# A transformer block with mLSTM and MoBA branches and a squared-ReLU MLP

A Trainium2 kernel in raw Bass, and a series of changes to it. Each change is traced through the code, then its result is given.

SP streams weight blocks from HBM into four `raw` slots; ACT copies each half slot into `w_hi` and DVE writes the remainder into `w_lo`, both four-deep rings. PE multiplies the high and low parts into PSUM banks, and ACT and DVE empty those banks for the branches, the output projection, the up projection and the down projection. The MLP runs in two passes `f`, each with eight up blocks followed by four down column blocks, of two weight blocks each, that `add_down` adds into `rows`. Ordering between engines is by explicit semaphores: `hi_made`, `lo_made` and `w_used` pace the weight ring, while counters such as `kept`, `up_read` and `down_read` tell PE that a bank has been read. SP stores each finished piece of `rows` after waiting on `down_read`.

## The inputs

The reference program's inputs, by name, type and shape:

~~~text
x: float32 [1, 256, 2048]
norm_mix: float32 [1, 2048]
w_in: float32 [1, 2048, 10248]
b_if: float32 [1, 8]
norm_h_mlstm: float32 [1, 1024]
norm_q_moba: float32 [1, 128]
norm_k_moba: float32 [1, 128]
w_branch_a: float32 [1, 1024, 2048]
w_branch_b: float32 [1, 1024, 2048]
w_out: float32 [1, 2048, 2048]
norm_mlp: float32 [1, 2048]
w_up: float32 [1, 2048, 8192]
w_down: float32 [1, 8192, 2048]
~~~

## The kernel

This version passes the check below. Parts that the changes do not touch are left out, as marked.

~~~python
from contextlib import ExitStack
import concourse.bass as bass
from concourse import mybir
P = 128
S, D, FF = 256, 2048, 8192
M = S // P
NA, DK, DV = 4, 128, 256
NB, DH = 8, 128
L = 128
CAP = 15.0
EPS = 1e-6
N = 512
KT = D // P
KL = 4
KH = 2
RAW = 4
RING = 4
IF = 2 * NA
IF_COL = 2 * NA * DK + 2 * NA * DV
B_COL = IF_COL + IF
G_COL = B_COL + 3 * NB * DH
W_IN_COLS = [B_COL + N * i for i in range(6)] + [N * i for i in range(6)]
N_WIN = len(W_IN_COLS)
NN = D // N
B_BRANCH = N_WIN
B_OUT = B_BRANCH + 3 * NN
B_UP = B_OUT + NN
FB = 16
MASKED = 30000.0
FAR = 1.0e30
# ... lines 31 to 33 left out
ALU = mybir.AluOpType
ACT = mybir.ActivationFunctionType
AX = mybir.AxisListType.X
QK_BLOCKS = [0, 1, 2, 3, 6, 7]
P_IF_SUM, P_IF_ADD, P_IF_ROWS, P_IF_COLS = 9, 14, 25, 48
H_IF = 43
def p_moba(h):
    return 46 + 4 * h
def p_mlstm(h):
    return 80 + 4 * h
def p_sv(h):
    return 94 + 3 * h
P_HA = 112
VW = DV + 2
OA = NA * VW
def build(nc, x, norm_mix, w_in, b_if, norm_h, norm_q, norm_k, w_a, w_b, w_out, norm_mlp, w_up, w_down, out):
# ... lines 50 to 57 left out
    with ExitStack() as ctx:
        def sb(name, shape, dt=F32):
            return ctx.enter_context(nc.sbuf_tensor(name, shape, dt))
        def sem(name):
            return ctx.enter_context(nc.semaphore(name))
# ... lines 63 to 67 left out
        with nc.sbuf_tensor("attn", [P, 8192], F32) as attn:
# ... lines 69 to 76 left out
        rows = sb("rows", [P, M, OA + NA * DV])
        va = rows[:, :, 0:OA].rearrange("p m (h c) -> p m h c", c=VW)
        oa = rows[:, :, OA:OA + NA * DV]
        qTa = sb("qTa", [P, NA, S])
        kTa = sb("kTa", [P, NA, S])
        gate = sb("gate", [P, 2, M, N])
        gate_f = gate[:, :, :, :].rearrange("p a m n -> p (a m n)")
        sq = gate_f[:, 0:1024]
        e_t = gate_f[:, 0:768].rearrange("p (b c) -> p b c", b=2)
        up_pos = gate_f[:, 0:1024]
        up_sq = gate_f[:, 1024:2048]
        prob = sb("prob", [P, 2, 384])
        probT = sb("probT", [P, 2, 384])
        prob_f = prob[:, :, :].rearrange("p b c -> p (b c)")
        probT_f = probT[:, :, :].rearrange("p b c -> p (b c)")
        ident = sb("ident", [P, P])
        dist = sb("dist", [P, 384])
        dist_i = prob[:, 0, :].bitcast(I32)
        late = sb("late", [P, P])
        pick = sb("pick", [P, NA, P], F32R)
# ... lines 97 to 101 left out
        G_MIX, G_MLP, G_H, G_Q, G_K = 0, 16, 32, 40, 41
# ... lines 103 to 133 left out
        ps = ctx.enter_context(nc.psum_tensor("ps", [P, 8, 512], F32))
        def banks(a, b):
            return ps[:, a:b, :].rearrange("p b c -> p (b c)")
        landed = [sem(f"landed{i}") for i in range(RAW)]
# ... lines 138 to 149 left out
        sc_made, low_made, p_made, p_scaled, p_turned, pt_kept, hb_made, hb_hi, hb_lo = (
            sem(s) for s in ("sc_made", "low_made", "p_made", "p_scaled", "p_turned", "pt_kept",
                             "hb_made", "hb_hi", "hb_lo"))
        st_made, arg_made, e_made, wt_made, sv_made, num_kept, den_kept, hr_in, hr_made, ha_made, ha_turned, ha_hi, \
            ha_lo = (sem(s) for s in ("st_made", "arg_made", "e_made", "wt_made", "sv_made", "num_kept", "den_kept",
                                      "hr_in", "hr_made", "ha_made", "ha_turned", "ha_hi", "ha_lo"))
        mg_made, mg_turned, mg_hi, mg_lo = (sem(s) for s in ("mg_made", "mg_turned", "mg_hi", "mg_lo"))
        xr_landed, x2_summed, x2_turned, x2_hi, x2_lo = (
            sem(s) for s in ("xr_landed", "x2_summed", "x2_turned", "x2_hi", "x2_lo"))
        up_read, up_squared, up_turned, up_hi, up_lo_made = (
            sem(s) for s in ("up_read", "up_squared", "up_turned", "up_hi", "up_lo_made"))
        down_m0 = sem("down_m0")
        down_read, stored = sem("down_read"), sem("stored")
        dve_step, pool_step = sem("dve_step"), sem("pool_step")
        block = ctx.enter_context(nc.Block())
        def hn(n):
            return 8 * (B_BRANCH + 3 * n)
        @block.sync
        def _(sp):
            def load(blk, k, src):
                if not isinstance(blk, int) or blk >= 1:
                    sp.wait_ge(lo_made, 8 * blk - 8 + 2 * k + 2)
                    if not isinstance(blk, int):
                        sp.sem_inc(slot_clear, 1)
                sp.dma_start(raw[:, k, :, :], src).then_inc(landed[k], 16)
            first = slice(W_IN_COLS[0], W_IN_COLS[0] + N)
            for k in range(8):
                c = slice(2 * P * k, 2 * P * k + 2 * P)
                sp.dma_start(rows[:, :, c], x_t[:, :, c]).then_inc(x_landed[k], 16)
                if k == 0:
                    sp.dma_start(raw[:, 0, 0:KH, :], w_in_t[:, 0:KH, first]).then_inc(first_landed, 16)
                if k == 1:
                    sp.dma_start(raw[:, 0, KH:KL, :], w_in_t[:, KH:KL, first]).then_inc(landed[0], 16)
                if k in (3, 5, 7):
                    load(0, k // 2, w_in_t[:, KL * (k // 2):KL * (k // 2) + KL, first])
            for b in range(1, N_WIN):
                for k in range(4):
                    load(b, k, w_in_t[:, KL * k:KL * k + KL, W_IN_COLS[b]:W_IN_COLS[b] + N])
            def branch_loads(n):
                blk = B_BRANCH + 3 * n
                for g in range(2):
                    for k in range(4):
                        load(blk + g, k, w_in_t[:, KL * k:KL * k + KL, bass.ds(G_COL + D * g + N * n, N)])
                for k in range(4):
                    w = w_b_t if k < 2 else w_a_t
                    load(blk + 2, k, w[:, KL * (k % 2):KL * (k % 2) + KL, bass.ds(N * n, N)])
            branch_loads(0)
            sp.wait_ge(ha_turned, 1)
            sp.dma_start(rows[:, :, 0:D], x_t).then_inc(xr_landed, 16)
            with sp.Fori(1, NN) as n:
                branch_loads(n)
            with sp.Fori(0, NN) as n:
                for k in range(4):
                    load(B_OUT + n, k, w_out_t[:, KL * k:KL * k + KL, bass.ds(N * n, N)])
            for f in range(2):
                with sp.Fori(0, 8) as j:
                    for k in range(4):
                        load(B_UP + FB * f + j, k, w_up_t[:, KL * k:KL * k + KL, bass.ds(4096 * f + N * j, N)])
                with sp.Fori(0, NN) as n:
                    for k in range(8):
                        load(B_UP + FB * f + 8 + 2 * n + k // 4, k % 4,
                             w_down_t[:, 32 * f + KL * k:32 * f + KL * k + KL, bass.ds(N * n, N)])
            for n in range(NN):
                for m in range(M):
                    sp.wait_ge(down_read, M * (NN + n) + m + 1)
                    sp.dma_start(out_t[:, m, N * n:N * n + N], rows[:, m, N * n:N * n + N]).then_inc(stored, 16)
            sp.wait_ge(stored, 16 * NN * M)
        @block.gpsimd
        def _(pool):
            steps = [0]
            def link(ins):
                steps[0] += 1
                ins.then_inc(pool_step, 1)
                pool.wait_ge(pool_step, steps[0])
            link(pool.memset(ident[:, :], 0.0))
            pool.affine_select(out=ident[:, :], in_=ident[:, :], compare_op=ALU.not_equal, fill=1.0, base=0,
                               pattern=[[-1, P]], channel_multiplier=1).then_inc(c_pool, 1)
            pool.memset(half_pow[:, :], -0.5)
            pool.memset(ones_r[:, :], 1.0)
            pool.memset(late[:, :], 0.0)
            pool.memset(pick[:, :, :].bitcast(F32), 0.0)
            link(pool.memset(add2[:, :], 0.0))
            pool.affine_select(out=late[:, :], in_=late[:, :], compare_op=ALU.is_ge, fill=MASKED, base=0,
                               pattern=[[1, P]], channel_multiplier=-1)
            link(pool.affine_select(out=pick[:, :, :], in_=pick[:, :, :], compare_op=ALU.not_equal, fill=1.0, base=0,
                                    pattern=[[-1, NA], [0, P]], channel_multiplier=1))
            pool.affine_select(out=pick[:, :, :], in_=pick[:, :, :], compare_op=ALU.not_equal, fill=1.0, base=-32,
                               pattern=[[-1, NA], [0, P]], channel_multiplier=1)
            link(pool.affine_select(out=add2[:, :], in_=add2[:, :], compare_op=ALU.not_equal, fill=1.0, base=0,
                                    pattern=[[-1, IF]], channel_multiplier=1))
            link(pool.affine_select(out=add2[:, :], in_=add2[:, :], compare_op=ALU.not_equal, fill=1.0, base=-IF,
                                    pattern=[[-1, IF]], channel_multiplier=1))
            pool.iota(dist_i[:, 0:128], pattern=[[-1, P]], base=0, channel_multiplier=1)
            pool.iota(dist_i[:, 128:256], pattern=[[-1, P]], base=P, channel_multiplier=1)
            link(pool.iota(dist_i[:, 256:384], pattern=[[-1, P]], base=0, channel_multiplier=1))
            link(pool.tensor_copy(dist[:, :], dist_i[:, :]))
            for c in (0, 256):
                last = pool.affine_select(out=dist[:, c:c + P], in_=dist[:, c:c + P], compare_op=ALU.is_ge, fill=FAR,
                                          base=0, pattern=[[-1, P]], channel_multiplier=1)
            last.then_inc(c_pool, 1)
            def inverse_rms(out_ap, sum_ap, count, done):
                link(pool.tensor_scalar(sum_ap, sum_ap, 1.0 / count, EPS, ALU.mult, ALU.add))
                w = sum_ap.shape[-1]
                pool.tensor_tensor(out_ap, sum_ap, half_pow[:, 0:w], ALU.pow).then_inc(done, 1)
            pool.wait_ge(x_summed, M)
            inverse_rms(rstd[:, :], x_ss[:, :], D, rstd_made)
            pool.wait_ge(x_turned, 8)
            pool.memset(va[:, :, :, DV:VW], 1.0).then_inc(ones_made, 1)
            for i in range(4):
                pool.wait_ge(ss_made, i + 1)
                if i >= 1:
                    pool.wait_ge(nat_scaled, i)
                inverse_rms(rms[:, :], ssq[:, :], DH, rms_made)
            pool.wait_ge(hr_in, 1)
            inverse_rms(h_rms[:, :, :].rearrange("p m h -> p (m h)"), num_ss[:, :, :].rearrange("p m h -> p (m h)"),
                        DV, hr_made)
        @block.scalar
        def _(act):
            act.dma_start(mix_rows[:, :], norm_mix[0].rearrange("(t p) -> t p", p=P)).then_inc(mix_landed, 16)
            def load_constants():
                act.dma_start(g_rows[0:16, :], norm_mlp[0].rearrange("(t p) -> t p", p=P)).then_inc(c_landed, 16)
                act.dma_start(g_rows[16:24, :], norm_h[0].rearrange("(t p) -> t p", p=P)).then_inc(c_landed, 16)
                act.dma_start(g_rows[24:25, :], norm_q).then_inc(c_landed, 16)
                act.dma_start(g_rows[25:26, :], norm_k).then_inc(c_landed, 16)
                act.dma_start(bias_i[:, :], b_if[0, 0:NA].rearrange("(h a) -> h a", a=1)).then_inc(c_landed, 16)
                act.dma_start(bias_f[:, :], b_if[0, NA:IF].rearrange("(h a) -> h a", a=1)).then_inc(c_landed, 16)
                act.dma_start(wif[:, :, :], w_in_t[:, :, IF_COL:IF_COL + IF]).then_inc(wif_landed, 16)
            def split_hi(blk, k):
                if isinstance(blk, int) and 8 * blk + k == 0:
                    act.wait_ge(first_landed, 16)
                else:
                    act.wait_ge(landed[k // 2], 16 * blk + 16)
                if not isinstance(blk, int) or 8 * blk + k >= RING:
                    act.wait_ge(w_used, 8 * blk + k - RING + 1)
                act.activation(w_hi[:, k % RING, :, :], raw[:, k // 2, KH * (k % 2):KH * (k % 2) + KH, :],
                               ACT.Copy).then_inc(hi_made, 1)
            def keep_rows(g, dst, func=ACT.Copy):
                act.wait_ge(w_used, 8 * g + 8)
                for m in range(M):
                    last = act.activation(dst[:, m, :], ps[:, 2 * (g % 2) + m, :], func, scale=rstd[:, m:m + 1])
                last.then_inc(kept[g % 2], 1)
# ... lines 291 to 315 left out
            def exps_mlstm(h):
                act.wait_ge(arg_made, h + 1)
                e = e_t[:, h % 2, :]
                diag = e.rearrange("p (b c) -> p b c", c=128)[:, 0:3:2, :]
                act.activation(diag, diag, ACT.Exp, scale=-1.0)
                act.activation(e[:, 128:256], ps[:, 4, 128:256], ACT.Exp, scale=-1.0,
                               bias=cols[:, 2, h:h + 1]).then_inc(e_made, 1)
# ... lines 323 to 412 left out
            def keep_gate(n, a):
                if not isinstance(n, int):
                    act.wait_ge((mg_turned, mg_made)[a], n)
                act.wait_ge(w_used, 8 * (B_BRANCH + 3 * n + a) + 8)
                for m in range(M):
                    last = act.activation(gate[:, a, m, :], ps[:, 2 * a + m, :], ACT.Sigmoid, scale=rstd[:, m:m + 1])
                last.then_inc(kept[a], 1)
            def merged_hi(n):
                act.wait_ge(mg_turned, n + 1)
                act.activation(merged[:, bass.ds(4 * n, 4), 0, :], banks(4, 6).rearrange("p (t c) -> p t c", t=4),
                               ACT.Copy).then_inc(mg_hi, 1)
# ... lines 424 to 458 left out
            for H in range(8 * B_OUT + 8, 8 * B_UP + 12):
                for i in range(NN):
                    if H == 8 * (B_OUT + i) + 13:
                        act.wait_ge(kept[i % 2], 15 + i // 2)
                        if i >= 1:
                            act.wait_ge(x2_summed, i)
# ... lines 465 to 476 left out
                split_hi(H // 8, H % 8)
            feats = [branch, merged]
            for f in range(2):
                blk0 = B_UP + FB * f
                for half in range(2):
                    feat = feats[half]
                    with act.Fori(0, 2) as jj:
                        for u in range(2):
                            j = 4 * half + 2 * jj + u
                            act.wait_ge(w_used, 8 * (blk0 + j) + 8)
                            act.activation(up_pos, banks(4 + 2 * u, 6 + 2 * u), ACT.Relu).then_inc(up_read, 1)
                            for i in range(12, 20):
                                if i == 13:
                                    act.wait_ge(up_read, 8 * f + j + 1)
                                    act.activation(up_sq, up_pos, ACT.Square).then_inc(up_squared, 1)
                                if i == 18:
                                    act.wait_ge(up_turned, 8 * f + j + 1)
                                    act.activation(feat[:, bass.ds(4 * (2 * jj + u), 4), 0, :],
                                                   banks(2 * u, 2 * u + 2).rearrange("p (t c) -> p t c", t=4),
                                                   ACT.Copy).then_inc(up_hi, 1)
                                split_hi(blk0 + j + i // 8, i % 8)
                with act.Fori(0, NN if f == 0 else 3) as n:
                    for i in range(12, 28):
                        split_hi(blk0 + 8 + 2 * n + i // 8, i % 8)
                if f == 1:
                    for k in range(4, 8):
                        split_hi(blk0 + 15, k)
        @block.vector
        def _(dve):
            steps = [0]
            def link(ins):
                steps[0] += 1
                ins.then_inc(dve_step, 1)
                dve.wait_ge(dve_step, steps[0])
            def split_lo(blk, k):
                dve.wait_ge(hi_made, 8 * blk + k + 1)
                dve.tensor_tensor(w_lo[:, k % RING, :, :], raw[:, k // 2, KH * (k % 2):KH * (k % 2) + KH, :],
                                  w_hi[:, k % RING, :, :].bitcast(F32), ALU.subtract).then_inc(lo_made, 1)
            def turned_lo(dst, tiles, b0, gain):
                for i, t in enumerate(tiles):
                    last = dve.scalar_tensor_tensor(
                        out=dst[:, t, 1, :], in0=ps[:, b0 + i // 2, S * (i % 2):S * (i % 2) + S],
                        scalar=g_col[:, gain + i:gain + i + 1], in1=dst[:, t, 0, :].bitcast(F32),
                        op0=ALU.mult, op1=ALU.subtract)
                return last
            def turn_blocks(dst, src, first, last, done=None):
                dst = dst.rearrange("p (t m c) -> p m t c", m=M, c=P)
                src = src.rearrange("p m (t c) -> p m t c", c=P)
                for block in range(first, last):
                    r, q = 32 * (block // 4), 32 * (block % 4)
                    turned = dve.transpose(dst[q:q + 32, :, :, r:r + 32], src[r:r + 32, :, :, q:q + 32])
                if done is not None:
                    turned.then_inc(done, 1)
            def if_rows():
                lo, hi = slice(0, L), slice(L, 2 * L)
                link(dve.scalar_tensor_tensor(out=lf[:, :], in0=gi[:, 1, :], scalar=0.0, in1=t_l[:, :],
                                              op0=ALU.min, op1=ALU.subtract))
                for c in (lo, hi):
                    link(dve.tensor_tensor_scan(bcum[:, c], ones_r[:, :], lf[:, c], 0.0, ALU.mult, ALU.add))
                link(dve.tensor_tensor(a_r[:, :], gi[:, 0, :], bcum[:, :], ALU.subtract))
            def if_max_rows():
                lo, hi = slice(0, L), slice(L, 2 * L)
                link(dve.tensor_tensor_scan(g_r[:, lo], a_r[:, lo], a_r[:, lo], 0.0, ALU.max, ALU.max))
                link(dve.tensor_scalar(lw_r[:, :], a_r[:, lo], bcum[:, L - 1:L], None, ALU.add))
                link(dve.tensor_tensor(m1[:, :], bcum[:, L - 1:L], g_r[:, L - 1:L], ALU.add))
                link(dve.tensor_tensor_scan(g_r[:, hi], a_r[:, hi], a_r[:, hi], m1[:, 0:1], ALU.max, ALU.max))
                link(dve.tensor_copy(g_parts[0:NA, :], g_r[:, :]))
                dve.tensor_tensor(g_parts[32:32 + NA, :], g_r[:, :], g_parts[0:NA, :].bitcast(F32), ALU.subtract)
                dve.tensor_tensor(m_r[:, :], bcum[:, :], g_r[:, :], ALU.add).then_inc(if_dve, 1)
            def jobs(H):
                if H == 8:
                    dve.wait_ge(g_turned, 2)
                    link(dve.tensor_copy(g_col[:, 16:42], ps[:, 3, 16:42]))
                    dve.tensor_scalar(g_col[:, G_Q:G_Q + 1], g_col[:, G_Q:G_Q + 1], DH ** -0.5, None,
                                      ALU.mult).then_inc(g_kept, 1)
                if H == 8:
                    dve.wait_ge(if_hi, 1)
                    w = wif2[:, 0:KT * 16].rearrange("p (t c) -> p t c", c=16)
                    dve.tensor_tensor(w[:, :, IF:16], wif[:, :, :], w[:, :, 0:IF].bitcast(F32),
                                      ALU.subtract).then_inc(if_lo, 1)
                for i in range(4):
                    n3 = nat[i % 2].rearrange("p m (h c) -> p (m h) c", c=DH)
                    if H == 8 * i + 14:
                        dve.wait_ge(kept[i % 2], i // 2 + 1)
                        dve.wait_ge(rms_made, i + 1)
                        dve.tensor_tensor(n3, n3, rms[:, :].unsqueeze(2).to_broadcast([P, 8, DH]),
                                          ALU.mult).then_inc(nat_scaled, 1)
                    if H == 8 * i + 15:
                        dve.wait_ge(nat_scaled, i + 1)
                        if i == 1:
                            dve.wait_ge(if_dve, 2)
                        if i == 2:
                            dve.wait_ge(qk_kept, 1)
                        if i == 3:
                            dve.wait_ge(qk_kept, 2)
                            dve.wait_ge(if_dve, 3)
                        turn_blocks(banks(4 + 2 * (i % 2), 6 + 2 * (i % 2)), nat[i % 2], 0, 8)
                    if H == 8 * i + 16:
                        turn_blocks(banks(4 + 2 * (i % 2), 6 + 2 * (i % 2)), nat[i % 2], 8, 16, qk_turned)
                    if H == 62 + 5 * i:
                        b = 6 + i // 2
                        dve.wait_ge(kept[b % 2], b // 2 + 1)
                        dve.wait_ge(qk_kept, 4 + i)
                        if i == 0:
                            dve.wait_ge(if_dve, 6)
                        turn_blocks(ps[:, 7, :], nat[b % 2][:, :, S * (i % 2):S * (i % 2) + S], 0, 8)
                    if H == 63 + 5 * i:
                        b = 6 + i // 2
                        turn_blocks(ps[:, 7, :], nat[b % 2][:, :, S * (i % 2):S * (i % 2) + S], 8, 16, qk_turned)
                if H == P_IF_ADD + 5:
                    dve.wait_ge(if_pe, 2)
                    dve.memset(g_parts.bitcast(F32), 0.0)
                    for m in range(M):
                        last = dve.tensor_scalar(if_nat[:, m, :], ps[:, 7, IF * m:IF * m + IF], rstd[:, m:m + 1], None,
                                                 ALU.mult)
                    last.then_inc(if_dve, 1)
                if H == P_IF_ROWS + 8:
                    dve.wait_ge(if_pe, 3)
                    for a, bias in enumerate((bias_i, bias_f)):
                        last = dve.tensor_scalar(gi[:, a, :], ps[0:NA, 7, S * a:S * a + S], bias[:, 0:1], 1.0 / CAP,
                                                 ALU.add, ALU.mult)
                    last.then_inc(if_dve, 1)
                if H == H_IF + 1:
                    dve.wait_ge(if_act, 2)
                    link(dve.tensor_scalar(gi[:, :, :], gi[:, :, :], CAP, None, ALU.mult))
                    dve.scalar_tensor_tensor(out=t_e[:, :], in0=gi[:, 1, :], scalar=-1.0, in1=gi[:, 1, :],
                                             op0=ALU.mult, op1=ALU.max).then_inc(if_dve, 1)
                if H == H_IF + 3:
                    dve.wait_ge(if_act, 4)
                    if_rows()
                if H == H_IF + 4:
                    if_max_rows()
                if H == P_IF_COLS + 5:
                    dve.wait_ge(if_pe, 4)
                    dve.tensor_copy(cols[:, :, :], ps[:, 7, 0:5 * NA].rearrange("p (a h) -> p a h", h=NA))\
                       .then_inc(if_dve, 1)
                for h in range(NB):
                    pr = prob[:, h % 2, :]
                    if H == p_moba(h) + 5:
                        dve.wait_ge(sc_made, h + 1)
                        if h == 0:
                            dve.wait_ge(c_pool, 2)
                        else:
# ... lines 620 to 625 left out
                    if H == p_moba(h) + 7:
# ... lines 627 to 629 left out
                        dve.tensor_scalar(pr[:, 128:384], pr[:, 128:384], psum_r[:, h % 2, 1:2], None,
                                          ALU.mult).then_inc(p_scaled, 1)
                    if H == p_moba(h) + 18:
                        dve.wait_ge(hb_hi, h + 1)
                        dve.tensor_tensor(branch[:, NB + h, 1, :], ps[:, 6, 0:S], branch[:, NB + h, 0, :].bitcast(F32),
                                          ALU.subtract).then_inc(hb_lo, 1)
                for h in range(NA):
                    e = e_t[:, h % 2, :]
                    if H == p_mlstm(h) + 5:
# ... lines 639 to 641 left out
                        dve.scalar_tensor_tensor(out=e[:, 256:384], in0=ps[:, 4, 128:256], scalar=cols[:, 1, h:h + 1],
                                                 in1=late[:, :], op0=ALU.subtract, op1=ALU.max).then_inc(arg_made, 1)
                    if H == p_mlstm(h) + 7:
                        dve.wait_ge(e_made, h + 1)
                        dve.tensor_tensor(wt[:, h, :], e, ps[:, 7, 0:384], ALU.mult).then_inc(wt_made, 1)
                    if H == p_sv(h) + 5:
                        dve.wait_ge(num_kept, h + 1)
                        dve.tensor_copy(den[:, :, h], ps[:, 5:7, DV:DV + 1].rearrange("p m c -> p (m c)"))\
                           .then_inc(den_kept, 1)
                if H == p_sv(NA - 1) + 6:
                    dve.wait_ge(if_act, 5)
                    dve.wait_ge(den_kept, NA)
                    link(dve.scalar_tensor_tensor(out=den[:, :, :], in0=den[:, :, :], scalar=-1.0, in1=den[:, :, :],
                                                  op0=ALU.mult, op1=ALU.max))
                    link(dve.tensor_tensor(den[:, :, :], den[:, :, :], floor[:, :, :], ALU.max))
                    link(dve.reciprocal(den_r[:, :, :], den[:, :, :]))
                    link(dve.tensor_tensor(num_ss[:, :, :], num_ss[:, :, :], den_r[:, :, :], ALU.mult))
                    dve.tensor_tensor(num_ss[:, :, :], num_ss[:, :, :], den_r[:, :, :], ALU.mult).then_inc(hr_in, 1)
                if H == p_sv(NA - 1) + 8:
                    dve.wait_ge(hr_made, 1)
# ... lines 662 to 671 left out
            def gated_b(n):
                dve.wait_ge(w_used, 8 * (B_BRANCH + 3 * n) + 20)
                dve.wait_ge(kept[1], 7 + 2 * n)
                for m in range(M):
                    last = dve.tensor_tensor(gate[:, 1, m, :], gate[:, 1, m, :], ps[:, m, :], ALU.mult)
                last.then_inc(kept[0], 1)
            def gated_a(n):
                dve.wait_ge(w_used, 8 * (B_BRANCH + 3 * n) + 24)
                for m in range(M):
                    last = dve.tensor_tensor(gate[:, 0, m, :], gate[:, 0, m, :], ps[:, 2 + m, :], ALU.mult)
                last.then_inc(kept[1], 1)
                dve.wait_ge(kept[0], 8 + 2 * n)
                dve.wait_ge(kept[1], 8 + 2 * n)
                dve.tensor_tensor(gate_f[:, 0:1024], gate_f[:, 0:1024], gate_f[:, 1024:2048],
                                  ALU.add).then_inc(mg_made, 1)
            def turn_merged(n, i):
                if i == 28:
                    dve.wait_ge(mg_made, n + 1)
                    turn_blocks(banks(4, 6), gate[:, 0, :, :], 0, 6)
                if i == 29:
                    turn_blocks(banks(4, 6), gate[:, 0, :, :], 6, 11)
                if i == 30:
                    turn_blocks(banks(4, 6), gate[:, 0, :, :], 11, 16, mg_turned)
            def merged_lo(n):
                dve.wait_ge(mg_hi, n + 1)
                mg = merged[:, bass.ds(4 * n, 4), :, :]
                dve.tensor_tensor(mg[:, :, 1, :], banks(4, 6).rearrange("p (t c) -> p t c", t=4),
                                  mg[:, :, 0, :].bitcast(F32), ALU.subtract).then_inc(mg_lo, 1)
            dve.memset(wif2[:, :].bitcast(F32), 0.0).then_inc(if_dve, 1)
            dve.wait_ge(g_turned, 1)
            dve.tensor_copy(g_col[:, 0:16], ps[:, 3, 0:16]).then_inc(g_kept, 1)
            dve.wait_ge(g_kept, 1)
            for k in range(8):
                dve.wait_ge(xh_made, k + 1)
                turned_lo(xT, (2 * k, 2 * k + 1), 4 + k % 4, G_MIX + 2 * k).then_inc(xl_made, 1)
                split_lo(0, k)
            for H in range(8, hn(1) + 8):
                jobs(H)
# ... lines 710 to 727 left out
            for H in range(8 * B_OUT + 8, 8 * B_UP + 12):
                for i in range(NN):
                    if H == 8 * (B_OUT + i) + 11:
                        dve.wait_ge(w_used, 8 * (B_OUT + i) + 8)
                        dve.wait_ge(xr_landed, 16)
                        for m in range(M):
                            r = rows[:, m, N * i:N * i + N]
                            last = dve.tensor_tensor(r, r, ps[:, 2 * (i % 2) + m, :], ALU.add)
                        last.then_inc(kept[i % 2], 1)
                    x2 = rows[:, :, N * i:N * i + N]
                    if H == 8 * (B_OUT + i) + 12:
                        dve.wait_ge(kept[i % 2], 15 + i // 2)
                        turn_blocks(banks(4, 6) if i < 3 else banks(0, 2), x2, 0, 8)
                    if H == 8 * (B_OUT + i) + 13:
                        turn_blocks(banks(4, 6) if i < 3 else banks(0, 2), x2, 8, 16, x2_turned)
                    if H == 8 * (B_OUT + i) + 14:
                        dve.wait_ge(x2_hi, i + 1)
                        turned_lo(xT, range(4 * i, 4 * i + 4), 4 if i < 3 else 0, G_MLP + 4 * i).then_inc(x2_lo, 1)
                if H == 8 * B_UP + 8:
                    dve.wait_ge(x2_summed, NN)
                    link(dve.tensor_reduce(x2_ms[:, :], x2_ss[:, :, :], AX, ALU.add))
                    link(dve.tensor_scalar(x2_ms[:, :], x2_ms[:, :], 1.0 / D, EPS, ALU.mult, ALU.add))
                    link(dve.reciprocal(x2_q[:, :], x2_ms[:, :]))
                split_lo(H // 8, H % 8)
            def add_down(f, n):
                for m in range(M):
                    if m == 0:
                        dve.wait_ge(down_m0, NN * f + n + 1)
                    else:
                        dve.wait_ge(w_used, 8 * (B_UP + FB * f + 8 + 2 * n) + 16)
                    r = rows[:, m, bass.ds(N * n, N)]
                    b = (4 + 2 * n) % 8 + m if isinstance(n, int) else 4 + 2 * n + m
                    dve.scalar_tensor_tensor(out=r, in0=ps[:, bass.ds(b, 1), :].rearrange("p a c -> p (a c)"),
                                             scalar=x2_q[:, m:m + 1], in1=r, op0=ALU.mult,
                                             op1=ALU.add).then_inc(down_read, 1)
            feats = [branch, merged]
            for f in range(2):
                blk0 = B_UP + FB * f
                for half in range(2):
                    feat = feats[half]
                    with dve.Fori(0, 2) as jj:
                        for u in range(2):
                            j = 4 * half + 2 * jj + u
                            turned = banks(2 * u, 2 * u + 2)
                            squared = up_sq.rearrange("p (m n) -> p m n", m=M)
                            for i in range(12, 20):
                                if i == 14:
                                    dve.wait_ge(up_squared, 8 * f + j + 1)
                                    turn_blocks(turned, squared, 0, 4)
                                if i == 15:
                                    turn_blocks(turned, squared, 4, 8)
                                if i == 16:
                                    turn_blocks(turned, squared, 8, 12)
                                if i == 17:
                                    turn_blocks(turned, squared, 12, 16, up_turned)
                                if i == 18:
                                    dve.wait_ge(up_hi, 8 * f + j + 1)
                                    ft = feat[:, bass.ds(4 * (2 * jj + u), 4), :, :]
                                    dve.tensor_tensor(ft[:, :, 1, :], turned.rearrange("p (t c) -> p t c", t=4),
                                                      ft[:, :, 0, :].bitcast(F32), ALU.subtract).then_inc(up_lo_made, 1)
                                split_lo(blk0 + j + i // 8, i % 8)
                def down_splits(first, last):
                    for i in range(first, last):
                        split_lo(blk0 + 8 + i // 8, i % 8)
                down_splits(12, 20)
                for n in range(NN):
                    add_down(f, n)
                    down_splits(20 + 16 * n, min(36 + 16 * n, 76 if f == 0 else 64))
        @block.tensor
        def _(pe):
            def half_rows(blk, k, b0, feat, t0, start=False, stop=False, first_done=None):
                pe.wait_ge(lo_made, 8 * blk + k + 1)
                for m in range(M):
                    for i in range(KH):
                        t, s = t0 + i, k % RING
                        hi = feat[:, t, 0, P * m:P * m + P]
                        lo = feat[:, t, 1, P * m:P * m + P]
                        first, end = start and i == 0, stop and i == KH - 1
                        o = ps[:, b0 + m, :] if isinstance(b0, int) else \
                            ps[:, bass.ds(b0 + m, 1), :].rearrange("p a c -> p (a c)")
                        pe.matmul(o, hi, w_hi[:, s, i, :], start=first, stop=False)
                        pe.matmul(o, hi, w_lo[:, s, i, :], start=False, stop=False)
                        last = pe.matmul(o, lo, w_hi[:, s, i, :], start=False, stop=end)
                    if m == 0 and first_done is not None:
                        last.then_inc(first_done, 1)
                last.then_inc(w_used, 1)
            def turn(dst_bank, col, src):
                r, c = src.shape
                return pe.transpose(ps[0:c, dst_bank, col:col + r], src, ident[0:r, 0:r])
            def turn_rows(b0, tiles, src, done):
                for i, t in enumerate(tiles):
                    for m in range(M):
                        last = turn(b0 + i // 2, S * (i % 2) + P * m, src[:, m, P * t:P * t + P])
                last.then_inc(done, 1)
            def turn_x(k):
                pe.wait_ge(x_landed[k], 16)
                if k >= 4:
                    pe.wait_ge(xl_made, k - 3)
                turn_rows(4 + k % 4, (2 * k, 2 * k + 1), rows, x_turned)
            def beside(p):
                if p == P_IF_SUM:
                    pe.wait_ge(if_lo, 1)
                    for t in range(KT):
                        last = pe.matmul(ps[:, 7, :], wif2[:, 16 * t:16 * t + P],
                                         xT[:, t, :, :].rearrange("p a c -> p (a c)"), start=t == 0, stop=t == KT - 1)
                    last.then_inc(if_pe, 1)
                if p == P_IF_ADD:
                    pe.wait_ge(if_act, 1)
                    pe.wait_ge(c_pool, 2)
                    for m in range(M):
                        for a in range(2):
                            last = pe.matmul(ps[:, 7, IF * m:IF * m + IF], if_raw[:, a, P * m:P * m + P], add2[:, :],
                                             start=a == 0, stop=a == 1)
                    last.then_inc(if_pe, 1)
                if p == P_IF_ROWS:
                    pe.wait_ge(if_dve, 2)
                    pe.wait_ge(qk_kept, 2)
                    for a in range(2):
                        for m in range(M):
                            last = turn(7, S * a + P * m, if_nat[:, m, NA * a:NA * a + NA])
                    last.then_inc(if_pe, 1)
                if p == P_IF_COLS:
                    pe.wait_ge(if_dve, 5)
                    pe.wait_ge(qk_kept, 4)
                    for i, r in enumerate((a_r[:, 0:L], a_r[:, L:S], lw_r[:, :], m_r[:, 0:L], m_r[:, L:S])):
                        last = turn(7, NA * i, r)
                    last.then_inc(if_pe, 1)
                for h in range(NB):
                    if p == p_moba(h):
# ... lines 857 to 881 left out
                for h in range(NA):
# ... lines 883 to 893 left out
                    if p == p_sv(h):
# ... lines 895 to 905 left out
                        pe.matmul(ps[:, 6, 0:VW], wt[:, h, 128:256], v0, start=True, stop=False)
                        pe.matmul(ps[:, 6, 0:VW], wt[:, h, 256:384], v1, start=False, stop=True).then_inc(sv_made, 1)
                if p == P_HA:
                    pe.wait_ge(ha_made, 1)
                    turn_rows(4, range(8), oa, ha_turned)
            pe.wait_ge(c_pool, 1)
            def keep_warm(n):
                for _ in range(n):
                    pe.matmul(ps[:, 2, 0:P], ident[:, :], ident[:, :], start=True, stop=True)
# ... lines 915 to 920 left out
            for b in range(N_WIN):
                if b >= 2:
                    pe.wait_ge(kept[b % 2], b // 2)
                elif b == 1:
                    pe.wait_ge(g_kept, 2)
# ... lines 926 to 936 left out
            def branch_block(n, after):
                blk = B_BRANCH + 3 * n
                for a in range(2):
                    pe.wait_ge(kept[a], 6 + 2 * n)
                    for k in range(8):
                        half_rows(blk + a, k, 2 * a, xT, 2 * k, start=k == 0, stop=k == 7)
                        after(8 * a + k)
                for k in range(8):
                    a = k // 4
                    if k % 4 == 0:
                        pe.wait_ge(kept[a], 7 + 2 * n)
                        if isinstance(n, int):
                            pe.wait_ge((hb_lo, ha_lo)[a], (NB, 1)[a])
# ... lines 950 to 954 left out
            for i in range(NN):
                pe.wait_ge(kept[i % 2], 14 + i // 2)
                for k in range(8):
                    if i == 0 and k % 2 == 0:
                        pe.wait_ge(mg_lo, k // 2 + 1)
                    half_rows(B_OUT + i, k, 2 * (i % 2), merged, 2 * k, start=k == 0, stop=k == 7)
            for f in range(2):
                blk0 = B_UP + FB * f
                for j in range(2):
                    if f == 1:
                        pe.wait_ge(down_read, M * (j + 1))
                    for k in range(8):
                        if f == 0 and j == 0 and k in (0, 6):
                            pe.wait_ge(x2_lo, 3 + k // 6)
                        half_rows(blk0 + j, k, 4 + 2 * j, xT, 2 * k, start=k == 0, stop=k == 7)
                with pe.Fori(1, 4) as jj:
                    for u in range(2):
                        pe.wait_ge(up_read, 8 * f + 2 * jj + u - 1)
                        for k in range(8):
                            half_rows(blk0 + 2 * jj + u, k, 4 + 2 * u, xT, 2 * k, start=k == 0, stop=k == 7)
                for pair in range(2):
                    pe.wait_ge(up_read, 8 * f + 7 + pair)
                    with pe.Fori(0, 2) as n:
                        for i in range(16):
                            if pair == 0 and i % 2 == 0:
                                pe.wait_ge(up_lo_made, 8 * f + i // 2 + 1)
                            half_rows(blk0 + 8 + 4 * pair + 2 * n + i // 8, i % 8, 4 * (1 - pair) + 2 * n,
                                      branch if i < 8 else merged, 2 * (i % 8), start=i == 0, stop=i == 15,
                                      first_done=down_m0 if i == 15 else None)
_INS = ['x', 'norm_mix', 'w_in', 'b_if', 'norm_h_mlstm', 'norm_q_moba', 'norm_k_moba', 'w_branch_a', 'w_branch_b',
        'w_out', 'norm_mlp', 'w_up', 'w_down']
_OUTS = [((1, S, D), 'float32')]
def kernel(**inputs):
# ... lines 988 to 993 left out
    for name in _INS:
        a = _np.ascontiguousarray(inputs[name])
        arrays[f"in_{name}_dram"] = a
        args.append(nc.dram_tensor(f"in_{name}_dram", a.shape, _mybir.dt.from_np(a.dtype), kind="ExternalInput").ap())
    for i, (shape, dtype) in enumerate(_OUTS):
        dt = _mybir.dt.from_np(_np.dtype(dtype))
        args.append(nc.dram_tensor(f"out_{i}_dram", shape, dt, kind="ExternalOutput").ap())
# ... lines 1001 to 1005 left out
~~~

## The check

Each version is built for the chip and then run in the instruction-level simulator with its race detector on. The run must end, and the outputs must be finite and agree with the reference within bounds. A version can fail by a data race (a PSUM bank conflict among them), a semaphore race, a deadlock, NaN or inf, wrong values, a read of memory that it has not written, or a refusal by the build. The simulator fills memory that was never written with NaN and refuses most reads of bytes that still belong to an earlier tile.

## Change 1, to the kernel above

~~~diff
--- before.py
+++ after.py
@@ -962,7 +962,10 @@
                 blk0 = B_UP + FB * f
                 for j in range(2):
                     if f == 1:
-                        pe.wait_ge(down_read, M * (j + 1))
+                        pe.wait_ge(down_read, M * 2 * (j + 1))
+                    elif j == 1:
+                        pe.wait_ge(kept[0], 16)
+                        pe.wait_ge(kept[1], 16)
                     for k in range(8):
                         if f == 0 and j == 0 and k in (0, 6):
                             pe.wait_ge(x2_lo, 3 + k // 6)
~~~

The PE program now waits for twice the earlier `down_read` counts before each of the first two up blocks of the second pass, and in the first pass waits for 16 on `kept[0]` and `kept[1]` before the second block. Two things are to be checked: whether `add_down` can bring `down_read` to 8 without work PE issues after that wait, and whether `kept[0]` and `kept[1]` both reach 16 by then.

`add_down` adds one to `down_read` per row tile, so the first pass yields `NN` × `M` = 8; the new waits ask for 4 and 8. Its last call, for `n` = 3, needs `down_m0` at 4 and `w_used` at 8 × 42 + 16 = 352, which is the end of the first pass's down blocks. Before that call DVE splits through `down_splits(52, 68)`, that is weight half 355, and ACT's `split_hi` for that half asks `w_used` for 355 - 4 + 1 = 352. PE has issued all of that work before either wait, so both counts arrive.

In the output projection DVE itself executes `dve.wait_ge(kept[i % 2], 15 + i // 2)`: 16 on `kept[0]` at `i` = 2 and 16 on `kept[1]` at `i` = 3. The add behind the latter needs `w_used` 224, which precedes every up block. DVE raises `x2_lo` to 4 after passing both, and PE awaits that 4 at `k` = 6 of block 0. Both counts therefore stand when PE reaches block 1.

Verdict: it passes the check.

Result: the version passed the check.

## Change 2, to the kernel above

~~~diff
--- before.py
+++ after.py
@@ -212,8 +212,13 @@
             for n in range(NN):
                 for m in range(M):
                     sp.wait_ge(down_read, M * (NN + n) + m + 1)
-                    sp.dma_start(out_t[:, m, N * n:N * n + N], rows[:, m, N * n:N * n + N]).then_inc(stored, 16)
-            sp.wait_ge(stored, 16 * NN * M)
+                    if n < NN - 1 or m == 0:
+                        sp.dma_start(out_t[:, m, N * n:N * n + N], rows[:, m, N * n:N * n + N]).then_inc(stored, 16)
+            c = N * (NN - 1)
+            sp.dma_start(out_t[:, 1, c:c + S], rows[:, 1, c:c + S]).then_inc(stored, 16)
+            sp.wait_ge(down_read, 2 * M * NN + 1)
+            sp.dma_start(out_t[:, 1, c + S:c + N], rows[:, 1, c + S:c + N]).then_inc(stored, 16)
+            sp.wait_ge(stored, 16 * (NN * M + 1))
         @block.gpsimd
         def _(pool):
             steps = [0]
~~~

The store of the last column block's second row tile is split into two DMAs, the second behind a further wait on `down_read`, and the final wait on `stored` is raised to match. Two things are to be checked: whether the increments of `stored` add up to `16 * (NN * M + 1)`, and whether `add_down` increments `down_read` at least `2 * M * NN + 1` times.

The loop visits four values of `n` and two of `m`, and `if n < NN - 1 or m == 0` admits 6 + 1 = 7 stores. The two half stores after it make 9, each adding 16 to `stored`, so 144 matches `16 * (NN * M + 1)` provided that all nine are issued.

`add_down` runs one `scalar_tensor_tensor` per row tile, each ending in `.then_inc(down_read, 1)`: two per call. `for n in range(NN)` inside `for f in range(2)` makes eight calls, so `down_read` ends at 16. The last tile is still one instruction over all 512 columns. SP's wait at `n` = 3, `m` = 1 already asks for 2 × 7 + 1 + 1 = 16, the whole count.

After the first half store, `sp.wait_ge(down_read, 2 * M * NN + 1)` asks for 17. DVE's final call is followed only by `down_splits(68, 64)`, an empty range, so no increment remains. SP stands there, the ninth store is never issued, `stored` stops at 128, and the program cannot end.

Verdict: it deadlocks.

Result: the version deadlocked.

~~~text
DeadlockException: Deadlock detected!
simulate(): machine quiescent with 5 timeline(s) still parked — deadlock:
  The program has branches, so an instruction said to be still to come may never run.
  Core 0: SP is stuck at I-620 (DMACopy, kernel.py:220): down_read (Sem178) is 16 and must be >= 17. Everything found on this core that adds to it has run; DVE I-4429 (TensorScalarPtr, kernel.py:765) is the last in program order.
  Core 0: DVE is stuck at I-9170 (EventSemaphore, just after kernel.py:765): barrier_Pool_Activation_PE_DVE_SP_release (Sem97) is 0 and must be >= 1. PL I-9175 (EventSemaphore) would add 4, but comes 1 instruction after I-9174, where PL is stuck.
[cut]
~~~

## Change 3, to the kernel above

This one passes the check and is taken as given; a later change starts from it.

~~~diff
--- before.py
+++ after.py
@@ -811,6 +811,21 @@
                     if m == 0 and first_done is not None:
                         last.then_inc(first_done, 1)
                 last.then_inc(w_used, 1)
+            def half_cols(blk, k, q0):
+                pe.wait_ge(lo_made, 8 * blk + k + 1)
+                s = k % RING
+                def by_hi(j, i):
+                    t = KH * k + i
+                    return pe.matmul(ps[:, q0 + j, :], w_hi[:, s, i, P * j:P * j + P],
+                                     xT[:, t, :, :].rearrange("p a c -> p (a c)"), start=t == 0, stop=t == KT - 1)
+                def by_lo(j, i):
+                    return pe.matmul(ps[:, q0 + j, 0:S], w_lo[:, s, i, P * j:P * j + P], xT[:, KH * k + i, 0, :],
+                                     start=False, stop=False)
+                for j in range(4):
+                    for part in (by_lo, by_hi) if k == 7 else (by_hi, by_lo):
+                        for i in range(KH):
+                            last = part(j, i)
+                last.then_inc(w_used, 1)
             def turn(dst_bank, col, src):
                 r, c = src.shape
                 return pe.transpose(ps[0:c, dst_bank, col:col + r], src, ident[0:r, 0:r])
~~~

## Change 4, on top of change 3

~~~diff
--- before.py
+++ after.py
@@ -83,8 +83,8 @@
         gate_f = gate[:, :, :, :].rearrange("p a m n -> p (a m n)")
         sq = gate_f[:, 0:1024]
         e_t = gate_f[:, 0:768].rearrange("p (b c) -> p b c", b=2)
-        up_pos = gate_f[:, 0:1024]
-        up_sq = gate_f[:, 1024:2048]
+        up_lo = gate_f[:, 0:1024].rearrange("p (j t) -> p j t", j=4)
+        up_sq = gate_f[:, 1024:2048].rearrange("p (j t) -> p j t", j=4)
         prob = sb("prob", [P, 2, 384])
         probT = sb("probT", [P, 2, 384])
         prob_f = prob[:, :, :].rearrange("p b c -> p (b c)")
@@ -156,8 +156,8 @@
         mg_made, mg_turned, mg_hi, mg_lo = (sem(s) for s in ("mg_made", "mg_turned", "mg_hi", "mg_lo"))
         xr_landed, x2_summed, x2_turned, x2_hi, x2_lo = (
             sem(s) for s in ("xr_landed", "x2_summed", "x2_turned", "x2_hi", "x2_lo"))
-        up_read, up_squared, up_turned, up_hi, up_lo_made = (
-            sem(s) for s in ("up_read", "up_squared", "up_turned", "up_hi", "up_lo_made"))
+        up_kept, up_read, up_squared, up_hi, up_lo_made = (
+            sem(s) for s in ("up_kept", "up_read", "up_squared", "up_hi", "up_lo_made"))
         down_m0 = sem("down_m0")
         down_read, stored = sem("down_read"), sem("stored")
         dve_step, pool_step = sem("dve_step"), sem("pool_step")
@@ -483,16 +483,13 @@
                     with act.Fori(0, 2) as jj:
                         for u in range(2):
                             j = 4 * half + 2 * jj + u
+                            q0 = 4 * ((u + 1) % 2)
                             act.wait_ge(w_used, 8 * (blk0 + j) + 8)
-                            act.activation(up_pos, banks(4 + 2 * u, 6 + 2 * u), ACT.Relu).then_inc(up_read, 1)
+                            act.activation(up_lo, ps[:, q0:q0 + 4, S:2 * S], ACT.Copy).then_inc(up_kept, 1)
                             for i in range(12, 20):
-                                if i == 13:
-                                    act.wait_ge(up_read, 8 * f + j + 1)
-                                    act.activation(up_sq, up_pos, ACT.Square).then_inc(up_squared, 1)
-                                if i == 18:
-                                    act.wait_ge(up_turned, 8 * f + j + 1)
-                                    act.activation(feat[:, bass.ds(4 * (2 * jj + u), 4), 0, :],
-                                                   banks(2 * u, 2 * u + 2).rearrange("p (t c) -> p t c", t=4),
+                                if i == 14:
+                                    act.wait_ge(up_squared, 8 * f + j + 1)
+                                    act.activation(feat[:, bass.ds(4 * (2 * jj + u), 4), 0, :], up_sq,
                                                    ACT.Copy).then_inc(up_hi, 1)
                                 split_hi(blk0 + j + i // 8, i % 8)
                 with act.Fori(0, NN if f == 0 else 3) as n:
@@ -768,23 +765,18 @@
                     with dve.Fori(0, 2) as jj:
                         for u in range(2):
                             j = 4 * half + 2 * jj + u
-                            turned = banks(2 * u, 2 * u + 2)
-                            squared = up_sq.rearrange("p (m n) -> p m n", m=M)
+                            q0 = 4 * ((u + 1) % 2)
+                            dve.wait_ge(up_kept, 8 * f + j + 1)
+                            dve.tensor_tensor(up_sq, ps[:, q0:q0 + 4, 0:S], up_lo, ALU.add).then_inc(up_read, 1)
+                            dve.wait_ge(up_read, 8 * f + j + 1)
+                            dve.scalar_tensor_tensor(out=up_sq, in0=up_sq, scalar=0.0, in1=up_sq, op0=ALU.max,
+                                                     op1=ALU.mult).then_inc(up_squared, 1)
                             for i in range(12, 20):
                                 if i == 14:
-                                    dve.wait_ge(up_squared, 8 * f + j + 1)
-                                    turn_blocks(turned, squared, 0, 4)
-                                if i == 15:
-                                    turn_blocks(turned, squared, 4, 8)
-                                if i == 16:
-                                    turn_blocks(turned, squared, 8, 12)
-                                if i == 17:
-                                    turn_blocks(turned, squared, 12, 16, up_turned)
-                                if i == 18:
                                     dve.wait_ge(up_hi, 8 * f + j + 1)
                                     ft = feat[:, bass.ds(4 * (2 * jj + u), 4), :, :]
-                                    dve.tensor_tensor(ft[:, :, 1, :], turned.rearrange("p (t c) -> p t c", t=4),
-                                                      ft[:, :, 0, :].bitcast(F32), ALU.subtract).then_inc(up_lo_made, 1)
+                                    dve.tensor_tensor(ft[:, :, 1, :], up_sq, ft[:, :, 0, :].bitcast(F32),
+                                                      ALU.subtract).then_inc(up_lo_made, 1)
                                 split_lo(blk0 + j + i // 8, i % 8)
                 def down_splits(first, last):
                     for i in range(first, last):
@@ -977,16 +969,19 @@
                 blk0 = B_UP + FB * f
                 for j in range(2):
                     if f == 1:
-                        pe.wait_ge(down_read, M * (j + 1))
+                        pe.wait_ge(down_read, M * 2 * (j + 1))
+                    elif j == 1:
+                        pe.wait_ge(kept[0], 16)
+                        pe.wait_ge(kept[1], 16)
                     for k in range(8):
                         if f == 0 and j == 0 and k in (0, 6):
                             pe.wait_ge(x2_lo, 3 + k // 6)
-                        half_rows(blk0 + j, k, 4 + 2 * j, xT, 2 * k, start=k == 0, stop=k == 7)
+                        half_cols(blk0 + j, k, 4 * ((j + 1) % 2))
                 with pe.Fori(1, 4) as jj:
                     for u in range(2):
                         pe.wait_ge(up_read, 8 * f + 2 * jj + u - 1)
                         for k in range(8):
-                            half_rows(blk0 + 2 * jj + u, k, 4 + 2 * u, xT, 2 * k, start=k == 0, stop=k == 7)
+                            half_cols(blk0 + 2 * jj + u, k, 4 * ((u + 1) % 2))
                 for pair in range(2):
                     pe.wait_ge(up_read, 8 * f + 7 + pair)
                     with pe.Fori(0, 2) as n:
~~~

The up projection now uses `half_cols`, producing features on partitions in four banks per block, so the transposes go and ACT and DVE combine, square and split the result through `up_lo` and `up_sq`. Two things are to be checked: whether every bank `half_cols` restarts has been read by its last consumer, and whether `up_lo` and `up_sq` keep each block until both engines have read it.

`half_cols` fills banks 4 to 7 for even blocks and 0 to 3 for odd ones. ACT copies columns 256 to 511 and raises `up_kept`; DVE waits for it, adds columns 0 to 255 and raises `up_read`, which thus counts blocks read by both. From block 2 PE waits for the count through block `j` - 2, the previous holder. In the first pass `x2_lo` 3 frees banks 4 and 5, and PE awaited `ha_lo` for the `P_HA` transposes in 6 and 7. `x2_lo` 4 and `kept` at 16 free 0 to 3. In the second pass, `down_read` 4 and 8 cover `add_down` on banks 4 to 7 and 0 to 3. The down pairs wait for `up_read` 7 and 8 of their pass.

ACT rewrites `up_lo` only after waiting for `up_squared`, which follows DVE's add. DVE rewrites `up_sq` after waiting for `up_hi` and issuing its own subtract; the `lo_made` of the splits behind that subtract, PE's `w_used` and ACT's next `up_kept`, which DVE awaits, order the rewrite after it. `up_read` fences add from square. ACT splits 12 and 13 before awaiting `up_squared`, and DVE raises `up_squared` and splits 12 and 13 before awaiting `up_hi`, so neither blocks the other.

Verdict: it passes the check.

Result: the version passed the check.

## Change 5, on top of change 4

~~~diff
--- before.py
+++ after.py
@@ -158,7 +158,7 @@
             sem(s) for s in ("xr_landed", "x2_summed", "x2_turned", "x2_hi", "x2_lo"))
         up_kept, up_read, up_squared, up_hi, up_lo_made = (
             sem(s) for s in ("up_kept", "up_read", "up_squared", "up_hi", "up_lo_made"))
-        down_m0 = sem("down_m0")
+        down_m0, last_half = sem("down_m0"), sem("last_half")
         down_read, stored = sem("down_read"), sem("stored")
         dve_step, pool_step = sem("dve_step"), sem("pool_step")
         block = ctx.enter_context(nc.Block())
@@ -750,13 +750,20 @@
                 for m in range(M):
                     if m == 0:
                         dve.wait_ge(down_m0, NN * f + n + 1)
+                    elif f == 0 or n < NN - 1:
+                        dve.wait_ge(w_used, 8 * (B_UP + FB * f + 8 + 2 * n) + 16)
+                    b = (4 + 2 * n) % 8 + m
+                    if f == 1 and n == NN - 1 and m == 1:
+                        dve.wait_ge(last_half, 1)
+                        halves = ((0, S), (S, N))
                     else:
-                        dve.wait_ge(w_used, 8 * (B_UP + FB * f + 8 + 2 * n) + 16)
-                    r = rows[:, m, bass.ds(N * n, N)]
-                    b = (4 + 2 * n) % 8 + m if isinstance(n, int) else 4 + 2 * n + m
-                    dve.scalar_tensor_tensor(out=r, in0=ps[:, bass.ds(b, 1), :].rearrange("p a c -> p (a c)"),
-                                             scalar=x2_q[:, m:m + 1], in1=r, op0=ALU.mult,
-                                             op1=ALU.add).then_inc(down_read, 1)
+                        halves = ((0, N),)
+                    for c, d in halves:
+                        if c > 0:
+                            dve.wait_ge(w_used, 8 * (B_UP + FB * f + 8 + 2 * n) + 16)
+                        r = rows[:, m, N * n + c:N * n + d]
+                        dve.scalar_tensor_tensor(out=r, in0=ps[:, b, c:d], scalar=x2_q[:, m:m + 1], in1=r,
+                                                 op0=ALU.mult, op1=ALU.add).then_inc(down_read, 1)
             feats = [branch, merged]
             for f in range(2):
                 blk0 = B_UP + FB * f
@@ -802,21 +809,6 @@
                         last = pe.matmul(o, lo, w_hi[:, s, i, :], start=False, stop=end)
                     if m == 0 and first_done is not None:
                         last.then_inc(first_done, 1)
-                last.then_inc(w_used, 1)
-            def half_cols(blk, k, q0):
-                pe.wait_ge(lo_made, 8 * blk + k + 1)
-                s = k % RING
-                def by_hi(j, i):
-                    t = KH * k + i
-                    return pe.matmul(ps[:, q0 + j, :], w_hi[:, s, i, P * j:P * j + P],
-                                     xT[:, t, :, :].rearrange("p a c -> p (a c)"), start=t == 0, stop=t == KT - 1)
-                def by_lo(j, i):
-                    return pe.matmul(ps[:, q0 + j, 0:S], w_lo[:, s, i, P * j:P * j + P], xT[:, KH * k + i, 0, :],
-                                     start=False, stop=False)
-                for j in range(4):
-                    for part in (by_lo, by_hi) if k == 7 else (by_hi, by_lo):
-                        for i in range(KH):
-                            last = part(j, i)
                 last.then_inc(w_used, 1)
             def turn(dst_bank, col, src):
                 r, c = src.shape
@@ -976,12 +968,12 @@
                     for k in range(8):
                         if f == 0 and j == 0 and k in (0, 6):
                             pe.wait_ge(x2_lo, 3 + k // 6)
-                        half_cols(blk0 + j, k, 4 * ((j + 1) % 2))
+                        half_rows(blk0 + j, k, 4 + 2 * j, xT, 2 * k, start=k == 0, stop=k == 7)
                 with pe.Fori(1, 4) as jj:
                     for u in range(2):
                         pe.wait_ge(up_read, 8 * f + 2 * jj + u - 1)
                         for k in range(8):
-                            half_cols(blk0 + 2 * jj + u, k, 4 * ((u + 1) % 2))
+                            half_rows(blk0 + 2 * jj + u, k, 4 + 2 * u, xT, 2 * k, start=k == 0, stop=k == 7)
                 for pair in range(2):
                     pe.wait_ge(up_read, 8 * f + 7 + pair)
                     with pe.Fori(0, 2) as n:
~~~

The up blocks return to `half_rows`, `half_cols` is deleted, and `add_down` handles the final row tile in two halves, the first behind a new semaphore `last_half`. Two things are to be checked: whether the banks and layout `half_rows` writes are those the `up_lo` and `up_sq` instructions read at `q0`, and whether some instruction increments `last_half` before DVE needs it.

`half_rows` with `4 + 2 * j` puts row tile `m` in bank `4 + 2 * j + m`: block 0 fills banks 4 and 5, block 1 fills 6 and 7. ACT at `u` = 0 takes `q0` = 4 and reads `ps[:, q0:q0 + 4, S:2 * S]`, banks 4 to 7, after `w_used` 8 × 28 + 8 = 232, the end of block 0. PE then enters block 1. DVE met `kept` 16 before raising the `x2_lo` 4 that block 0 needed, and `lo_made` 233 comes from DVE's `H` loop, which splits through 235 before any `up_kept` wait. PE's first `up_read` wait is at block 2, so nothing orders its write of bank 6 against ACT's read. The Trainium skill's PSUM page makes that a collision. The layout is wrong too: columns 256 to 511 now hold features, not a low part.

`last_half` is created by this diff, whose only other line naming it is `dve.wait_ge(last_half, 1)`. DVE would stall there, but only at the second pass's last tile, long after the first pass's opening blocks race.

Verdict: it fails with a data race.

Result: the version failed with a data race.

~~~text
PsumBankConflict: PSUM bank conflict (core 0): Activation READ(ps) and the earlier PE WRITE(ps) both use PSUM bank 6, partitions 0-31, and nothing orders them: the earlier instruction is PE instruction #2977 and engine Activation is only synchronized with PE instructions through #2971. Two engines may not access one 2048-byte PSUM bank within the same 32-partition quadrant at the same time, reads included and whether or not their bytes overlap (here partitions 0-127 on PE and 0-127 on Activation): the bank is one single-ported RAM per partition and the hardware does not arbitrate. On trn2 the NEFF runs to completion and NRT reports TRAINIUM_NC_ERROR_TYPE_PSUM_COLLISION (NRT_EXEC_COMPLETED_WITH_ERR, code 1004), a colliding read can return corrupted data and a colliding Activation or DVE write is mostly dropped; measured for every pairing of a PE write, an Activation read or write and a DVE read or write in one block, clean across quadrants and across banks. Order the two with a semaphore wait, or put them on different banks. (neuron-cc's scheduler fences such pairs, in a pass concourse does not run; Tile serializes the accesses to each PSUM bank.)
[cut]
~~~
